# A change to a kernel

A Trainium2 kernel in raw Bass. Each change is traced through the code before it is run; then its result is given, and at the end why.

## The inputs

From the reference program:

~~~python
D_MODEL = 1024
BATCH = 1
SEQ = 256
DEPTH = 1
MIX_WIDTH = D_MODEL
SGU_GROUPS = 4
SGU_CH = D_MODEL // 8
SGU_WIDTH = SGU_GROUPS * SGU_CH
CHUNK = 128
DIFF_HEADS = 4
DIFF_QK_DIM = D_MODEL // 16
DIFF_V_DIM = 2 * DIFF_QK_DIM
DIFF_QK_WIDTH = DIFF_HEADS * 2 * DIFF_QK_DIM
DIFF_WIDTH = DIFF_HEADS * DIFF_V_DIM
Q_BLOCK = 128
IN_WIDTH = 2 * SGU_WIDTH + 2 * DIFF_QK_WIDTH + DIFF_WIDTH
MEM_LEN = 256
MEM_HEADS = 4
MEM_HEAD_DIM = D_MODEL // MEM_HEADS
MEM_WIDTH = MEM_HEADS * MEM_HEAD_DIM
N_GROUPS = 4
EXPERTS_PER_GROUP = 8
N_EXPERTS = N_GROUPS * EXPERTS_PER_GROUP
TOP_K = 2
D_EXPERT = D_MODEL // 2
EXPERT_BLOCK = 128
RMS_EPS = 1e-6
LN_EPS = 1e-5
N_MIXERS = 2
ATT_HEADS = 8
ATT_HEAD_DIM = D_MODEL // ATT_HEADS
MOBA_BLOCK = 256
MOBA_TOPK = 3
MOBA_QUERY_CHUNK = 32
MLSTM_HEADS = 8
MLSTM_DV = D_MODEL // MLSTM_HEADS
MLSTM_DQK = MLSTM_DV // 2
MLSTM_CHUNK = 64
GATE_SOFTCAP = 15.0
D_FF = 4 * D_MODEL
N_ATTN_LAYERS = (DEPTH + N_MIXERS - 1) // N_MIXERS
def setup_inputs(seed=0):
    out = dict(first_inputs(seed))
    for name, value in second_inputs(seed + 1).items():
        if name != "x":
            out[name + "_2"] = value
    return out
def setup_inputs(seed=0):
    import zlib
    import numpy as np
    out = dict(_drawn_inputs(seed))
    spreads = {}
    factors = {'sgu_ln_b': 3.914,
     'lambda_k1': 4.558,
     'lambda_q2': 4.616,
     'norm_xq': 2.844,
     'norm_mem': 3.618,
     'b_router_group': 50.016,
     'b_router_expert': 30.916,
     'norm_ffn': 3.055}
    for name, (base, spread) in spreads.items():
        noise = np.random.default_rng([zlib.crc32(name.encode()), seed]).standard_normal(out[name].shape)
        drawn = base * np.exp(spread * noise) if base else spread * noise
        out[name] = __import__('jax').numpy.asarray(drawn.astype(out[name].dtype))
    for name, factor in factors.items():
        out[name] = (out[name] * factor).astype(out[name].dtype)
    return out
~~~

## The kernel

This version passes the check below. Parts that the changes do not touch are left out, as marked.

~~~python
import math
import concourse.bass as bass
from concourse import mybir
F32 = mybir.dt.float32
I32 = mybir.dt.int32
F32R = mybir.dt.float32r
ALU = mybir.AluOpType
ACT = mybir.ActivationFunctionType
AX = mybir.AxisListType.X
P = 128
PIECE = 4096
UNIT = PIECE // 2
RING = 9
SLOTS = 64
TILE = 8192
NEG = -1.0e30
RMS_EPS = 1e-6
LN_EPS = 1e-5
class Count:
    def __init__(self, nc, name, order):
        self.sem = nc.alloc_semaphore(name)
        self.value = {}
        self.made = 0
        for key in order:
            self.value[key] = len(self.value) + 1
    def at(self, key):
        return self.sem, self.value[key]
    def inc(self, key):
        self.made += 1
        assert self.value[key] == self.made, key
        return self.sem, 1
class Chain:
    def __init__(self, nc, name):
        self.sem = nc.alloc_semaphore(name)
        self.made = 0
    def inc(self):
        self.made += 1
        return self.sem, 1
    def last(self):
        return self.sem, self.made
class Banks:
    def __init__(self, nc, plan, prefix):
        turn, kept, self.bank = list(range(8)), {}, {}
# ... lines 44 to 59 left out
    def freed(self, name):
        return self.free[self.bank[name]].at(name)
    def inc(self, name):
        return self.free[self.bank[name]].sem, 1
    def before(self, name):
        sem, value = self.freed(name)
        return (sem, value - 1) if value > 1 else None
class Loads:
    def __init__(self, nc):
        self.nc, self.sems = nc, {}
    def inc(self, name):
        if name not in self.sems:
            self.sems[name] = self.nc.alloc_semaphore("load_" + name)
        return self.sems[name], 16
    def after(self, name, n):
        return self.inc(name)[0], 16 * n
class Handoffs:
    AHEAD = 3
    def __init__(self, nc, prefix):
        names = ("built", "gathered", "rows", "turned", "xT", "routeT", "gate_up", "silu", "hidden",
                 "hidden_turned", "hiddenT", "down", "slot_weight", "y_high", "y", "scattered")
        self.sems = {name: nc.alloc_semaphore(prefix + name) for name in names}
        for name in names:
            nc.gpsimd.sem_inc(self.sems[name], self.AHEAD)
    def at(self, name, experts):
        return self.sems[name], experts + self.AHEAD
    def inc(self, name):
        return self.sems[name], 1
# ... lines 88 to 112 left out
def build_program(nc, a, out):
    _, S, D = a["x"].shape
    NH = S // P
# ... lines 116 to 123 left out
    NE = a["b_router_expert"].shape[1]
# ... lines 125 to 134 left out
    ROOT_D = float(D) ** -0.5
    assert ROOT_D == 2.0 ** -5
    PE, DVE, SC, POOL, SP = nc.tensor, nc.vector, nc.scalar, nc.gpsimd, nc.sync
    at = -(-nc.sbuf_base // 32) * 32
    ring = nc.alloc_sbuf_tensor("ring", [P, RING * PIECE], F32)
    arena = [nc.alloc_sbuf_tensor(f"arena{i}", [P, 2048], F32) for i in range(7)]
# ... lines 141 to 145 left out
    bc = nc.alloc_sbuf_tensor("gain_rows", [P, 1024], F32)
# ... lines 147 to 150 left out
    gains = nc.alloc_sbuf_tensor("gains", [P, 6, KC], F32)
    small = nc.alloc_sbuf_tensor("small", [P, 128], F32)
# ... lines 153 to 155 left out
    banks = [nc.alloc_psum_tensor(f"bank{i}", [P, 512], F32) for i in range(8)]
    def tok(t):
        return t[:, :].rearrange("p (h n) -> p h n", h=NH)
    def chunks(t):
        return t[:, :].rearrange("p (c t) -> p c t", t=S)
    X, XN, XT = tok(arena[0]), tok(arena[1]), chunks(arena[2])
    LOW0, LOW1 = slot_at(5), slot_at(5) + TILE
    def pieces(*slots):
        return [ring[:, o:o + UNIT] for s_ in slots for o in (s_ * PIECE, s_ * PIECE + UNIT)]
# ... lines 165 to 168 left out
    lanes2, parts2 = pieces(3, 4, 5, 6), weight_parts("w2", slot_at(0))
# ... lines 170 to 189 left out
    second = {
        "v0.0": half_rows(w_qkv, 4, 0), "v0.1": half_rows(w_qkv, 4, 1), "q0": columns(w_qkv, 0),
        "k0": columns(w_qkv, 4), "q1": columns(w_qkv, 1), "k1": columns(w_qkv, 5), "q2": columns(w_qkv, 2),
        "k2": columns(w_qkv, 6), "q3": columns(w_qkv, 3), "k3": columns(w_qkv, 7), "v1.0": half_rows(w_qkv, 5, 0),
        "v1.1": half_rows(w_qkv, 5, 1), "o0": row_pair(w_o2, 0), "o1": row_pair(w_o2, 1), "o2": row_pair(w_o2, 2),
        "o3": row_pair(w_o2, 3),
    }
    for i in range(NF):
        second[f"f{i}"] = columns(w_up2, i)
    for i in range(NF):
        second[f"y{i}"] = row_pair(w_down2, i)
    order1, order2 = list(first), list(second)
# ... lines 202 to 205 left out
    lane2_sem = [nc.alloc_semaphore(f"second_lane{i}") for i in range(len(lanes2))]
    slot_sem = [nc.alloc_semaphore(f"expert_slot{i}") for i in range(RING)]
    high1 = Count(nc, "first_high", order1)
    split1 = Count(nc, "first_split", order1)
    unit1 = Count(nc, "first_multiplied", order1)
    early1 = Count(nc, "first_tokens0", [u for u in order1 if u[:2] in ("v.", "va", "ou", "vm", "om")])
    high2 = Count(nc, "second_high", order2)
    split2 = Count(nc, "second_split", order2)
    unit2 = Count(nc, "second_multiplied", order2)
    early2 = Count(nc, "second_tokens0", [u for u in order2 if u[0] in "voy"])
# ... lines 216 to 224 stand in the diff
                   + [f"memT{h}{c}" for h in range(2) for c in range(2)] + ["oT0", "oT1"]
                   + [f"{t}{h}{c}" for t in ("xqT", "fT", "pT", "eT") for h in range(2) for c in range(2)])
    t_high = Count(nc, "turned_high", [f"{t}{h}{c}" for t in ("hT", "memT", "xqT", "pT", "eT") for h in range(2)
                                       for c in range(2)])
    heads = [f"d{u}" for u in range(8)] + [f"m{h}" for h in range(MH)] + [f"a{h}" for h in range(H2)]
    scored = Count(nc, "scored", heads)
# ... lines 231 to 251 left out
    own_v = Chain(nc, "vector_steps")
    own_s = Chain(nc, "scalar_steps")
    G_MIX, G_XQ, G_MEM, G_FFN, G_PRE2, G_FFN2 = range(6)
    GAIN_NAMES = ("norm_mix", "norm_xq", "norm_mem", "norm_ffn", "norm_mix_pre_2", "norm_ffn_pre_2")
    vv = arena[5][:, 0:1024].rearrange("p (h n) -> p h n", h=NH)
    sgu_raw = arena[6][:, 0:512].rearrange("p (g s) -> p g s", g=GROUPS)
    sgu_wT = arena[5][:, 1024:1536].rearrange("p (g t) -> p g t", g=GROUPS)
    sgu_bias = arena[6][0:1, 512:1024]
    lam_rows = arena[6][:, 1024:1024 + 4 * DQK].rearrange("p (i n) -> p i n", i=4)
    lam_tmp = arena[6][:, 1024 + 4 * DQK:1024 + 6 * DQK].rearrange("p (i n) -> p i n", i=2)
    lam = small[:, 40:44]
    neg_lam = lam[:, 0:1]
    subln = small[:, 0:1]
    minus_half = small[:, 8:16]
# ... lines 266 to 270 left out
    uT = arena[3][:, 0:1024].rearrange("p (g t) -> p g t", t=S)
    v = arena[3][:, 1024:2048].rearrange("p (h n) -> p h n", h=NH)
    vg = v.rearrange("p h (g c) -> p (h g) c", g=GROUPS)
    qT = arena[4][:, 0:1024].rearrange("p (g t) -> p g t", t=S)
    kT = arena[4][:, 1024:2048].rearrange("p (g t) -> p g t", t=S)
    o_sb = [arena[5][:, o:o + 512].rearrange("p (h n) -> p h n", n=P) for o in (1536, 0)]
    gated = [t.rearrange("p (g t) -> p g t", g=GROUPS) for t in (arena[5][:, 1536:2048], arena[6][:, 1024:1536])]
    memX, kmT = tok(arena[3]), chunks(arena[3])
    vm, qmT = tok(arena[5]), chunks(arena[6])
    BN, BA = DVE.BN_STATS_DIM, DVE.BN_AGGR_DIM
    G8 = NH * GROUPS
    moments = arena[6][:, 1536:1536 + G8 * BN].rearrange("p (g s) -> p g s", s=BN)
    mean_var = arena[6][:, 1664:1664 + G8 * BA].rearrange("p (g s) -> p g s", s=BA)
# ... lines 284 to 327 left out
        bank = open_bank(plan, u)
# ... lines 329 to 358 left out
    def round_high(u, order, lanes, lane_sem, parts, high, unit):
        n = order.index(u)
        SC.wait_ge(lane_sem[n % len(lanes)], 16 * (n // len(lanes) + 1))
        if n >= 2:
            SC.wait_ge(*unit.at(order[n - 2]))
        SC.activation(parts[n % 2][0][:, :], lanes[n % len(lanes)], ACT.Copy).then_inc(*high.inc(u))
    def evacuate(plan, name, dst, scale=1.0, func=None):
        SC.activation(dst, banks[plan.bank[name]][:, :], func or ACT.Copy, scale=scale).then_inc(*plan.inc(name))
    def turned_highs(plan, tag, h, dst, gain, count_tag=None):
        for c4 in range(2):
            name = f"{count_tag or tag}{h}{c4}"
            SC.wait_ge(*turned.at(name))
            for c in range(4):
                k = 4 * c4 + c
                last = SC.activation(dst[:, k, h * P:(h + 1) * P],
                                     banks[plan.bank[f"{tag}{h}{c4}"]][:, c * P:(c + 1) * P], ACT.Copy,
                                     scale=gains[:, gain, k:k + 1])
            last.then_inc(*t_high.inc(name))
    def square_sum(src, dump, name, s):
        SC.activation(dump, src, ACT.Square, scale=ROOT_D, accum_out=s).then_inc(*squares.inc(name))
    def scale_half(tag, h, dst, src):
        SC.wait_ge(*rstd.at(f"{tag}{h}"))
        SC.activation(dst[:, h, 512:1024], src[:, h, 512:1024], ACT.Copy, scale=stat(tag, h)).then_inc(*rows_s.inc(f"{tag}{h}"))
    def take_low(u, order, lanes, parts, high, split):
        n = order.index(u)
        DVE.wait_ge(*high.at(u))
        DVE.tensor_tensor(parts[n % 2][1][:, :], lanes[n % len(lanes)], parts[n % 2][0][:, :].bitcast(F32),
                          ALU.subtract).then_inc(*split.inc(u))
    def turned_lows(plan, tag, h, dst, gain, count_tag=None):
        high, low = dst
# ... lines 389 to 397 left out
    def mean_and_scale(tag, h, dst, src):
        name, r = f"{tag}{h}", stat(tag, h)
        DVE.wait_ge(*squares.at(name))
        DVE.tensor_scalar(r, r, RMS_EPS, None, ALU.add).then_inc(*meansq.inc(name))
        DVE.wait_ge(*rstd.at(name))
        DVE.tensor_scalar(dst[:, h, 0:512], src[:, h, 0:512], r, None, ALU.mult).then_inc(*rows_v.inc(name))
    def rsqrt(name, s):
        POOL.wait_ge(*meansq.at(name))
        POOL.tensor_tensor(s, s, minus_half[:, 0:s.shape[1]], ALU.pow).then_inc(*rstd.inc(name))
    def load_first(u):
        n = order1.index(u)
        if n >= len(lanes1):
            SP.wait_ge(*split1.at(order1[n - len(lanes1)]))
# ... lines 411 to 413 left out
    def load_row(name, src):
        SP.dma_start(bc[:, :], src.partition_broadcast(P).rearrange("q l n -> q (l n)")).then_inc(*loads.inc(name))
    def first_sync():
        for h in range(NH):
            SP.dma_start(X[:, h, :], a["x"][0, h * P:(h + 1) * P, :]).then_inc(*loads.inc(f"x{h}"))
        for u in order1[0:4]:
            load_first(u)
        SP.dma_start(sgu_raw, a["sgu_w"][0].rearrange("g t s -> t g s")).then_inc(*loads.inc("sgu"))
        for half, name in enumerate(("sgu_ln_g", "sgu_ln_b")):
            SP.dma_start(bc[:, 512 * half:512 * (half + 1)],
                         a[name].rearrange("l g c -> l (g c)").partition_broadcast(P)
                         .rearrange("q l n -> q (l n)")).then_inc(*loads.inc("sgu"))
        SP.dma_start(sgu_bias, a["sgu_b"].rearrange("l g c -> l (g c)")).then_inc(*loads.inc("sgu"))
# ... lines 427 to 429 left out
        SP.dma_start(subln, a["diff_subln"].rearrange("l (p o) -> p (l o)", o=1)).then_inc(*loads.inc("lambda"))
        for u in order1[4:8]:
            load_first(u)
        for i in (G_XQ, G_MEM, G_FFN, G_PRE2, G_FFN2):
            SP.dma_start(gains[:, i, :], a[GAIN_NAMES[i]]).then_inc(*loads.inc("gains"))
        for u in order1[8:29]:
            load_first(u)
        SP.wait_ge(*vgain.at(1))
        SP.wait_ge(*rows_v.at("mem1"))
        SP.wait_ge(*rows_s.at("mem1"))
        load_row("norm_final", a["norm_final"].rearrange("(l n) -> l n", l=1))
        load_first(order1[29])
        for n in range(2):
            w = (6 + 3 * n) % RING
            for i, src in enumerate((w_gate, w_up, w_down)):
                SP.wait_ge(*split1.at(order1[len(order1) - len(lanes1) + 2 * (3 * n + i) + 1]))
                dst = ring[:, (w + i) * PIECE:(w + i + 1) * PIECE]
                SP.dma_start(dst.rearrange("p (c n) -> p c n", n=D) if src is w_down else dst,
                             src[n]).then_inc(slot_sem[w + i], 16)
        SP.wait_ge(*unit1.at("om3"))
    def first_gpsimd():
        POOL.memset(ident[:, :], 0.0).then_inc(*consts.inc("zero"))
        POOL.memset(ones[:, :], 1.0).then_inc(*consts.inc("ones"))
        POOL.memset(minus_half, -0.5).then_inc(*consts.inc("half"))
        POOL.wait_ge(*consts.at("zero"))
        POOL.affine_select(out=ident[:, :], in_=ident[:, :], compare_op=ALU.not_equal, fill=1.0, base=0,
                           pattern=[[-1, P]], channel_multiplier=1).then_inc(*consts.inc("ident"))
        POOL.iota(alibi[:, :], pattern=[[1, S]], base=-P, channel_multiplier=-1,
                  allow_small_or_imprecise_dtypes=True).then_inc(*consts.inc("dist"))
        POOL.wait_ge(*consts.at("dist"))
        POOL.affine_select(out=alibi[:, :], in_=alibi[:, :], compare_op=ALU.is_ge, fill=NEG, base=P,
                           pattern=[[-1, S]], channel_multiplier=1).then_inc(*consts.inc("alibi"))
# ... lines 462 to 466 left out
        for n in range(NH):
            POOL.wait_ge(*vnorm.at(n))
            if n == 0:
                POOL.wait_ge(*loads.after("sgu", 4))
            POOL.tensor_tensor(v[:, n, :], v[:, n, :], bc[:, 0:512], ALU.mult).then_inc(*vgain.inc(f"m{n}"))
            POOL.wait_ge(*vgain.at(f"m{n}"))
            POOL.tensor_tensor(v[:, n, :], v[:, n, :], bc[:, 512:1024], ALU.add).then_inc(*vgain.inc(n))
        POOL.wait_ge(*bank1.freed("sguw"))
        POOL.affine_select(out=sgu_wT, in_=sgu_wT, compare_op=ALU.is_ge, fill=0.0, base=0,
                           pattern=[[0, GROUPS], [1, P]], channel_multiplier=-1).then_inc(*masked.inc("sguw"))
# ... lines 477 to 482 left out
        POOL.wait_ge(*applied.at("m3"))
        POOL.memset(tri, 1.0).then_inc(*consts.inc("tri1"))
        POOL.wait_ge(*consts.at("tri1"))
        POOL.affine_select(out=tri, in_=tri, compare_op=ALU.is_gt, fill=0.0, base=0, pattern=[[1, P]],
                           channel_multiplier=-1).then_inc(*consts.inc("tri"))
        POOL.iota(rank, pattern=[[-1, NE]], base=NE, channel_multiplier=0,
                  allow_small_or_imprecise_dtypes=True).then_inc(*consts.inc("rank"))
        rsqrt("ffn0", stat("ffn", 0))
        rsqrt("ffn1", stat("ffn", 1))
    def first_tensor():
# ... lines 493 to 569 left out
        def mem_apply(h):
            pT = scratch(h).rearrange("p (k q) -> p k q", q=S)
# ... lines 572 to 591 left out
        PE.wait_ge(*loads.after("sgu", 4))
        bank = open_bank(bank1, "sguw")
# ... lines 594 to 666 left out
        bank = open_bank(bank1, "logits")
# ... lines 668 to 681 left out
        bank = open_bank(bank1, "ranks")
# ... lines 683 to 688 left out
    def first_scalar():
        def high(u):
            round_high(u, order1, lanes1, lane1_sem, parts1, high1, unit1)
        def feature_out(u, dst, scale=1.0, func=None):
            SC.wait_ge(*unit1.at(u))
            evacuate(bank1, u, dst, scale, func)
        def diff_exp(u):
# ... lines 696 to 700 left out
            for i in range(2):
                last = SC.activation(sc[:, i, :], sc[:, i, :], ACT.Exp, bias=st[:, 2 + i:3 + i],
                                     accum_out=st[:, 4 + i:5 + i])
# ... lines 704 to 713 left out
        def mem_exp(h):
# ... lines 715 to 718 left out
            for qb in range(NH):
                last = SC.activation(sc[:, qb, :], s_ps[:, qb, :], ACT.Exp, bias=st[:, 2 + qb:3 + qb], scale=MSCALE,
                                     accum_out=st[:, 4 + qb:5 + qb])
# ... lines 722 to 733 left out
        SC.activation(small[:, 120:121], ones[:, 0:1], ACT.Square).then_inc(*own_s.inc())
# ... lines 735 to 801 left out
        for qb in range(NH):
            SC.wait_ge(*turned.at(f"oT{qb}"))
            SC.activation(mixedT[0][:, 4:8, qb * P:(qb + 1) * P],
                          banks[bank1.bank[f"oT{qb}"]][:, :].rearrange("p (h t) -> p h t", t=P), ACT.Copy,
                          scale=small[:, 1:2]).then_inc(*o_high.inc(qb))
# ... lines 807 to 875 left out
    def first_vector():
        def low(u):
            take_low(u, order1, lanes1, parts1, high1, split1)
        def diff_soft_a(u):
# ... lines 880 to 888 left out
            for i, name in enumerate((f"s{u}a", f"s{u}b")):
                DVE.scalar_tensor_tensor(out=sc[:, i, :], in0=alibi[:, S - nk:S], scalar=slopes[h],
                                         in1=banks[bank1.bank[name]][:, 0:nk], op0=ALU.mult,
                                         op1=ALU.add).then_inc(*bank1.inc(name))
# ... lines 893 to 897 left out
        def diff_soft_b(u):
# ... lines 899 to 906 left out
            DVE.scalar_tensor_tensor(out=sc[:, 0, :], in0=sc[:, 0, :], scalar=st[:, 6:7], in1=sc[:, 1, :],
                                     op0=ALU.mult, op1=ALU.add).then_inc(*softened.inc(f"d{u}"))
        def o_norm(qb):
# ... lines 910 to 915 left out
            DVE.tensor_reduce(ost, osq, AX, ALU.add).then_inc(*bank1.inc(f"O{qb}"))
            DVE.wait_ge(*bank1.freed(f"O{qb}"))
            DVE.tensor_scalar(ost, ost, 1.0 / P, RMS_EPS, ALU.mult, ALU.add).then_inc(*meansq.inc(f"o{qb}"))
            DVE.wait_ge(*rstd.at(f"o{qb}"))
# ... lines 920 to 940 left out
        def add_to_x(tag):
            for h in range(NH):
                DVE.wait_ge(*(early1 if h == 0 else unit1).at(f"{tag}3"))
                for j in range(2):
                    xs = X[:, h, 512 * j:512 * (j + 1)]
                    name = f"{tag}.{h}.{j}"
                    DVE.tensor_tensor(xs, banks[bank1.bank[name]][:, :], xs, ALU.add).then_inc(*bank1.inc(name))
# ... lines 948 to 964 left out
        DVE.tensor_scalar(var, mean_var[:, :, 1], LN_EPS, None, ALU.add).then_inc(*meansq.inc("sgu"))
        low("q0")
        DVE.wait_ge(*rstd.at("sgu"))
# ... lines 968 to 977 left out
        DVE.tensor_reduce(lam[:, 0:2], lam_tmp, AX, ALU.add).then_inc(*lam_done.inc("sums"))
# ... lines 979 to 981 left out
        DVE.tensor_scalar(lam[:, 0:1], lam[:, 0:1], -LAMBDA_INIT, None, ALU.add).then_inc(*lam_done.inc("neg"))
        DVE.tensor_scalar(small[:, 1:2], subln, 1.0 - LAMBDA_INIT, None, ALU.mult).then_inc(*lam_done.inc("subln"))
# ... lines 984 to 1070 left out
    def choose_experts():
# ... lines 1072 to 1090 left out
        DVE.memset(pos[:, :, NE:NE + 1], -1.0).then_inc(*own_v.inc())
        DVE.memset(wts[:, :, NE:NE + 1], 0.0).then_inc(*own_v.inc())
        DVE.wait_ge(*logits_mm.at("logits"))
        DVE.wait_ge(*consts.at("rank"))
        DVE.tensor_tensor(logits, banks[bank1.bank["logits"]][:, 0:128].rearrange("p (h n) -> p h n", h=NH)[:, :, 0:NR],
                          rb.unsqueeze(1).to_broadcast([P, NH, NR]), ALU.add).then_inc(*bank1.inc("logits"))
# ... lines 1097 to 1104 left out
        DVE.tensor_reduce(gate_g, eg, AX, ALU.add).then_inc(*own_v.inc())
# ... lines 1106 to 1112 left out
        for h in range(NH):
            DVE.tensor_reduce(el[:, h, :], tmp[:, h, :].rearrange("p (g e) -> p e g", g=NG), AX, ALU.add).then_inc(*own_v.inc())
# ... lines 1115 to 1120 left out
        DVE.scalar_tensor_tensor(out=el2, in0=hot1, scalar=-3.0e38, in1=el, op0=ALU.mult, op1=ALU.add).then_inc(*own_v.inc())
# ... lines 1122 to 1128 left out
        DVE.tensor_scalar(den, e2, 1.0, None, ALU.add).then_inc(*own_v.inc())
        first_max_d(hot2, EPG)
        DVE.reciprocal(den, den).then_inc(*chosen.inc("den"))
        DVE.tensor_tensor(asel, hot1, hot2, ALU.add).then_inc(*own_v.inc())
# ... lines 1133 to 1143 left out
        DVE.tensor_tensor(wsel, wsel, el2, ALU.add).then_inc(*own_v.inc())
        DVE.wait_ge(*own_v.last())
        over_groups(wts[:, 0, 0:NE], wsel, 0).then_inc(*own_v.inc())
        over_groups(wts[:, 1, 0:NE], wsel, 1).then_inc(*own_v.inc())
# ... lines 1148 to 1150 left out
        DVE.tensor_scalar(place, ranks[:, 0:2 * NE].rearrange("p (h n) -> p h n", h=NH), 1.0, None, ALU.add).then_inc(*own_v.inc())
# ... lines 1152 to 1154 left out
        DVE.tensor_scalar(place, place, -1.0, None, ALU.add).then_inc(*own_v.inc())
        DVE.tensor_reduce(den[:, 0, :], ranks[:, 2 * NE:3 * NE], AX, ALU.max).then_inc(*bank1.inc("ranks"))
# ... lines 1157 to 1164 left out
    ACC = banks[0:4]
    GATH, GU, DN, MISC = banks[4:8]
    NGU = 2 * DE // JT
    NY = D // JT
    ROWS = arena[4][:, 0:512]
    XTE = arena[4][:, 512:1024]
    SILU = arena[4][:, 1024:1024 + DE // JT]
    HID = arena[4][:, 1280:1280 + DE // JT]
    HT = arena[4][:, 1536:2048]
    YS = [rounded("y_high", 512, arena_at + 5 * TILE), rounded("y_low", 512, arena_at + 3 * TILE)]
    SLOT_WEIGHT = arena[3][:, 1024:1027]
    ONEHOT = arena[5][:, 512:512 + 3 * NH * SLOTS].rearrange("p (j h s) -> p j h s", j=3, h=NH)
    ROUTE = arena[5][:, 1024:1024 + 3 * NH * P].rearrange("p (j h s) -> p j h s", j=3, h=NH)
    ROUTET = rounded("routeT", 3 * NH * P, arena_at + 6 * TILE)[:, :].rearrange("p (j h t) -> p j h t", j=3, h=NH)
    SP_IOTA = arena[6][:, 1024:1024 + P]
    hn = XN.rearrange("t h (c p) -> t h c p", p=P)
# ... lines 1181 to 1202 left out
    def gate_up(q, n, w):
        PE.wait_ge(*q.at("xT", n + 1))
        PE.wait_ge(*q.at("hidden", n))
        wgu = ring[:, w * PIECE:(w + 2) * PIECE].rearrange("p (m c n) -> p m c n", m=2, c=KC)
        for k in range(KC):
            o = (k % CPT) * P + (k // CPT) * SLOTS
            for t in range(JT):
                last = PE.matmul(GU[t * SLOTS:(t + 1) * SLOTS, 0:NGU], XTE[:, o:o + SLOTS],
                                 wgu[:, :, k, t * (DE // JT):(t + 1) * (DE // JT)], start=k == 0, stop=k == KC - 1,
                                 tile_position=(0, t * SLOTS), skip_group_check=True)
        last.then_inc(*q.inc("gate_up"))
    def turn_hidden(q, n, route_read):
        PE.wait_ge(*q.at("hidden", n + 1))
        PE.wait_ge(*q.at("hiddenT", n))
        PE.wait_ge(*q.at("routeT", route_read))
        for i in range(HCH):
            last = PE.transpose(MISC[:, 256 + i * P:256 + (i + 1) * P], HID[:, i * P:(i + 1) * P], ident[:, :])
        last.then_inc(*q.inc("hidden_turned"))
# ... lines 1221 to 1227 stand in the diff
                last = PE.matmul(DN[t * SLOTS:(t + 1) * SLOTS, 0:NY], HT[:, o:o + SLOTS],
                                 wd[:, k, t * NY:(t + 1) * NY], start=k == 0, stop=k == K4 - 1,
                                 tile_position=(0, t * SLOTS), skip_group_check=True)
        last.then_inc(*q.inc("down"))
    def scatter(q, n, j, h, signal):
        PE.wait_ge(*q.at("y", n + 1))
# ... lines 1234 to 1246 left out
    def silu_out(q, n):
        SC.wait_ge(*q.at("gate_up", n + 1))
        SC.wait_ge(*q.at("hidden", n))
        SC.activation(SILU, GU[:, 0:DE // JT], ACT.Silu).then_inc(*q.inc("silu"))
    def hiddenT_out(q, n):
        SC.wait_ge(*q.at("hidden_turned", n + 1))
        SC.wait_ge(*q.at("down", n))
        SC.activation(HT[:, 0:HCH * P], MISC[:, 256:256 + HCH * P], ACT.Copy).then_inc(*q.inc("hiddenT"))
    def y_high_out(q, n, j):
        SC.wait_ge(*q.at("down", n + 1))
        SC.wait_ge(*q.at("scattered", n))
        SC.wait_ge(*q.at("slot_weight", n + 1))
        SC.activation(YS[0][:, :], DN[:, 0:NY], ACT.Copy, scale=SLOT_WEIGHT[:, j:j + 1]).then_inc(*q.inc("y_high"))
# ... lines 1260 to 1274 left out
    def routeT_out(q, n, j, scattered):
        DVE.wait_ge(*q.at("turned", n + 1))
        DVE.wait_ge(*q.at("scattered", scattered))
        DVE.tensor_reduce(SLOT_WEIGHT[:, j:j + 1], MISC[:, 0:NH * P], AX, ALU.add).then_inc(*q.inc("slot_weight"))
        DVE.tensor_scalar(ROUTET[:, j, :, :].rearrange("p h t -> p (h t)"), MISC[:, 0:NH * P], 0.0, None,
                          ALU.is_gt).then_inc(*q.inc("routeT"))
    def hidden_out(q, n):
        DVE.wait_ge(*q.at("silu", n + 1))
        DVE.wait_ge(*q.at("hidden_turned", n))
        DVE.tensor_tensor(HID, GU[:, DE // JT:NGU], SILU, ALU.mult).then_inc(*q.inc("hidden"))
    def y_low_out(q, n, j):
# ... lines 1286 to 1299 stand in the diff
    q = Handoffs(nc, "moe_")
    def tensor_step(n, n0, i, more=True, scatter_prev=True):
        w, j = slots_of(n0), n0 % 3
        if more:
            gather(q, n + 1, (j + 1) % 3)
        for part in (0, 1):
            PE.wait_ge(slot_sem[w + part], 16 * (n0 // 3 + 1) + 16 * i)
        gate_up(q, n, w)
        if more:
            turn_rows(q, n + 1, (j + 1) % 3, n)
        if scatter_prev:
            scatter(q, n - 1, (j + 2) % 3, 0, False)
        turn_hidden(q, n, n + 2 if more else n + 1)
# ... lines 1313 to 1319 stand in the diff
        silu_out(q, n)
        hiddenT_out(q, n)
        y_high_out(q, n, n0 % 3)
    def vector_step(n, n0, more=True):
        j = n0 % 3
        if more:
            build(q, n + 2, (j + 2) % 3, iota, n)
        hidden_out(q, n)
        if more:
            routeT_out(q, n + 1, (j + 1) % 3, n - 1)
            xT_out(q, n + 1)
        y_low_out(q, n, j)
# ... lines 1332 to 1348 left out
    scalar_step(0, 0)
    vector_step(0, 0)
    ROUNDS = (NE - 2) // 3
    assert NE == 2 + 3 * ROUNDS
    with nc.Fori(0, ROUNDS) as i:
# ... lines 1354 to 1367 stand in the diff
    spill = nc.values_load(spill_flag[0:1, 0:1], min_val=0, max_val=1)
    scatter(q, NE - 1, (NE - 1) % 3, 0, False)
    scatter(q, NE - 1, (NE - 1) % 3, 1, True)
# ... lines 1371 to 1390 stand in the diff
        rows_out(sq, n)
        silu_out(sq, n)
        hiddenT_out(sq, n)
        y_high_out(sq, n, 0)
    def spill_vector(e, n):
        build(sq, e, 0, SP_IOTA, n)
        xT_out(sq, n)
        routeT_out(sq, n, 0, n)
        hidden_out(sq, n)
        y_low_out(sq, n, 0)
    with nc.If(spill > 0):
        for engine in engines:
            engine.wait_ge(*q.at("scattered", NE))
        for m in range(passes):
            if m:
                DVE.wait_ge(*sq.at("built", m * NE))
            DVE.tensor_scalar(SP_IOTA, iota[:, :], float(SLOTS * (m + 1)), None, ALU.add).then_inc(spill_iota_sem, 1)
            DVE.wait_ge(spill_iota_sem, m + 1)
            with nc.Fori(0, NE) as e:
                n = e + m * NE
# ... lines 1411 to 1414 left out
        for engine in engines:
            engine.wait_ge(*sq.at("scattered", passes * NE))
    bank2 = Banks(nc, SECOND_BANKS, "second_")
    xT2 = [chunks(rounded("xT_high", 2048, arena_at + 2 * TILE)), chunks(rounded("xT_low", 2048, slot_at(2)))]
    o_parts = [chunks(rounded("o_high", 2048, arena_at + 6 * TILE)), chunks(rounded("o_low", 2048, slot_at(2) + TILE))]
    hidden_parts = [rounded("hidden_high", 8192, arena_at + 3 * TILE), rounded("hidden_low", 8192, slot_at(7))]
    hid = [t[:, :].rearrange("p (f t) -> p f t", t=S) for t in hidden_parts]
    q2T, k2T, v2 = chunks(arena[3]), chunks(arena[4]), tok(arena[5])
    part_sq = Count(nc, "part_squares", [f"{t}{h}{j}" for t in ("z", "a", "y") for h in range(NH) for j in range(2)])
    relu_done = Count(nc, "relu", range(NF))
    sq_high = Count(nc, "squared_high", range(NF))
# ... lines 1426 to 1447 stand in the diff
            load_second(u)
        SP.wait_ge(*added.at("a11"))
        load_row("ffn_post", a["norm_ffn_post_2"])
        for u in order2[25:]:
            load_second(u)
        for h in range(NH):
            for j in range(2):
                o = slice(512 * j, 512 * (j + 1))
                SP.wait_ge(*added.at(f"y{h}{j}"))
                SP.dma_start(out[0, h * P:(h + 1) * P, o], X[:, h, o]).then_inc(stored, 16)
# ... lines 1458 to 1465 stand in the diff
        rsqrt("pre1", stat("pre", 1))
        rsqrt("y0", small[:, 16:17])
        rsqrt("y1", small[:, 18:19])
    def second_tensor():
        def f(u, x, ready=()):
            features(u, bank2, split2, unit2, parts2, order2, x, ready)
        def r(u, x, into, first_row, n_rows, closing, ready=None):
            rows(u, bank2, split2, unit2, early2, parts2, order2, x, into, first_row, n_rows, closing, ready)
# ... lines 1474 to 1497 left out
        def own_apply(h):
            pT = scratch(h)
# ... lines 1500 to 1504 left out
            hd = slice(h * DH2, (h + 1) * DH2)
            PE.matmul(bank[:, 0:S], v2[:, 0, hd], pT[:, 0:S], start=True, stop=False)
            PE.matmul(bank[:, P:S], v2[:, 1, hd], pT[:, S:S + P], start=False, stop=True).then_inc(*applied.inc(f"a{h}"))
# ... lines 1508 to 1510 left out
        turn(bank2, "pT", [(rows_v.at(f"p{h}"),) for h in range(NH)])
        open_pair("v0")
        for half in range(2):
            r(f"v0.{half}", xT2, [["v0.0"], ["v0.1"]], 4 * half, 4, half == 1,
              [bank2.freed(f"pT{h}{half}") for h in range(NH)])
        f("q0", xT2)
        f("k0", xT2)
        f("q1", xT2)
        f("k1", xT2)
        own_scores(0)
        f("q2", xT2)
        own_scores(1)
        f("k2", xT2)
        own_scores(2)
        own_turn(0)
        f("q3", xT2)
# ... lines 1527 to 1529 left out
        f("k3", xT2)
# ... lines 1531 to 1534 left out
        r("v1.0", xT2, [["v1.0"], ["v1.1"]], 0, 4, False)
# ... lines 1536 to 1538 left out
        r("v1.1", xT2, [["v1.0"], ["v1.1"]], 4, 4, True)
# ... lines 1540 to 1556 left out
        turn(bank2, "fT", [(rows_v.at(f"pre{h}"), rows_s.at(f"pre{h}")) for h in range(NH)], "eT")
        PE.wait_ge(*bank2.freed("fT00"))
        PE.wait_ge(*bank2.freed("fT01"))
        for i in range(NF):
            f(f"f{i}", xT2, ("fT10", "fT11") if i == 0 else ())
        for i in range(NF):
            PE.wait_ge(*sq_low.at(i))
            out_rows("y", hid, i, NF)
    def second_scalar():
        def high(u):
            round_high(u, order2, lanes2, lane2_sem, parts2, high2, unit2)
        def part_squares(tag, h, names):
            s = small[:, 16 + 2 * h:18 + 2 * h]
            for j in range(2):
                SC.activation(tok(arena[2])[:, h, 512 * j:512 * (j + 1)], banks[bank2.bank[names[j]]][:, :], ACT.Square,
                              scale=ROOT_D, accum_out=s[:, j:j + 1]).then_inc(*part_sq.inc(f"{tag}{h}{j}"))
        def feature_out(u, dst, scale=1.0):
            SC.wait_ge(*unit2.at(u))
            evacuate(bank2, u, dst, scale)
        def own_exp(h):
            sc = scratch(h).rearrange("p (q k) -> p q k", q=NH)
            st = stats(h)
            SC.wait_ge(*negmax.at(f"a{h}"))
            for qb in range(NH):
                nk = (qb + 1) * P
                last = SC.activation(sc[:, qb, 0:nk], sc[:, qb, 0:nk], ACT.Exp, bias=st[:, 2 + qb:3 + qb],
                                     accum_out=st[:, 4 + qb:5 + qb])
            last.then_inc(*exped.inc(f"a{h}"))
        def own_turn_out(h):
            SC.wait_ge(*probs_turned.at(f"a{h}"))
            SC.activation(scratch(h)[:, 0:3 * P], banks[bank2.bank[f"t{h}"]][:, 0:3 * P], ACT.Copy).then_inc(*bank2.inc(f"t{h}"))
        def own_out(h):
            SC.wait_ge(*applied.at(f"a{h}"))
            SC.activation(o_parts[0][:, h, :], banks[bank2.bank[f"a{h}"]][:, 0:S], ACT.Copy).then_inc(*head_high.inc(f"a{h}"))
        def relu(i):
            SC.wait_ge(*unit2.at(f"f{i}"))
            SC.activation(scratch(2 * (i % 2)), banks[bank2.bank[f"f{i}"]][:, :], ACT.Relu).then_inc(*relu_done.inc(i))
# ... lines 1594 to 1613 stand in the diff
        high("q1")
        feature_out("k0", flat(k2T[:, 0:2, :]))
        high("k1")
        feature_out("q1", flat(q2T[:, 2:4, :]), float(DH2) ** -0.5)
        high("q2")
        feature_out("k1", flat(k2T[:, 2:4, :]))
# ... lines 1620 to 1641 left out
        high("o0")
# ... lines 1643 to 1645 left out
        high("o1")
# ... lines 1647 to 1658 left out
        part_squares("a", 0, ["o.0.0", "o.0.1"])
        SC.wait_ge(*unit2.at("o3"))
        part_squares("a", 1, ["o.1.0", "o.1.1"])
        for h in range(NH):
            SC.wait_ge(*added.at(f"a{h}1"))
            square_sum(X[:, h, :], XN[:, h, :], f"pre{h}", stat("pre", h))
            scale_half("pre", h, XN, X)
        turned_highs(bank2, "fT", 0, xT2[0], G_FFN2, "eT")
        turned_highs(bank2, "fT", 1, xT2[0], G_FFN2, "eT")
# ... lines 1668 to 1679 left out
        part_squares("y", 0, ["y.0.0", "y.0.1"])
        SC.wait_ge(*unit2.at(f"y{NF - 1}"))
        part_squares("y", 1, ["y.1.0", "y.1.1"])
    def second_vector():
        def low(u):
            take_low(u, order2, lanes2, parts2, high2, split2)
        def gained(tag, into, h, names):
            s = small[:, 16 + 2 * h:18 + 2 * h]
            for j in range(2):
                o = slice(512 * j, 512 * (j + 1))
                DVE.wait_ge(*part_sq.at(f"{tag}{h}{j}"))
                DVE.tensor_tensor(into[:, h, o], banks[bank2.bank[names[j]]][:, :], bc[:, o],
                                  ALU.mult).then_inc(*bank2.inc(names[j]))
            DVE.tensor_scalar(s[:, 0:1], s[:, 0:1], s[:, 1:2], RMS_EPS, ALU.add, ALU.add).then_inc(*meansq.inc(f"{tag}{h}"))
        def own_soft_a(h):
            sc = scratch(h).rearrange("p (q k) -> p q k", q=NH)
            s_ps = banks[bank2.bank[f"s{h}"]][:, :].rearrange("p (q k) -> p q k", q=NH)
            st = stats(h)
            DVE.wait_ge(*scored.at(f"a{h}"))
            if h >= NSETS:
                DVE.wait_ge(*applied.at(f"a{h - NSETS}"))
            for qb in range(NH):
                nk = (qb + 1) * P
                last = DVE.scalar_tensor_tensor(out=sc[:, qb, 0:nk], in0=alibi[:, S - nk:S], scalar=slopes2[h],
                                                in1=s_ps[:, qb, 0:nk], op0=ALU.mult, op1=ALU.add)
# ... lines 1705 to 1721 left out
        def own_low(h):
            DVE.wait_ge(*head_high.at(f"a{h}"))
            DVE.tensor_tensor(o_parts[1][:, h, :], banks[bank2.bank[f"a{h}"]][:, 0:S], o_parts[0][:, h, :].bitcast(F32),
                              ALU.subtract).then_inc(*bank2.inc(f"a{h}"))
        def add_post(tag, h):
            DVE.wait_ge(*rstd.at(f"{tag}{h}"))
            for j in range(2):
                o = slice(512 * j, 512 * (j + 1))
                DVE.scalar_tensor_tensor(out=X[:, h, o], in0=XN[:, h, o], scalar=small[:, 16 + 2 * h:17 + 2 * h],
                                         in1=X[:, h, o], op0=ALU.mult, op1=ALU.add).then_inc(*added.inc(f"{tag}{h}{j}"))
        def value_out(j, h):
            DVE.wait_ge(*(early2 if h == 0 else unit2).at(f"v{j}.1"))
            DVE.tensor_scalar(v2[:, h, 512 * j:512 * (j + 1)], banks[bank2.bank[f"v{j}.{h}"]][:, :], 1.0, None,
                              ALU.mult).then_inc(*bank2.inc(f"v{j}.{h}"))
        def squared(i):
            DVE.wait_ge(*relu_done.at(i))
            DVE.tensor_tensor(scratch(2 * (i % 2) + 1), banks[bank2.bank[f"f{i}"]][:, :], scratch(2 * (i % 2)),
                              ALU.mult).then_inc(*bank2.inc(f"f{i}"))
        def squared_low(i):
            DVE.wait_ge(*sq_high.at(i))
            o = slice(512 * i, 512 * (i + 1))
# ... lines 1743 to 1763 stand in the diff
        low("k0")
        low("q1")
        low("k1")
        low("q2")
        low("k2")
        own_soft_a(0)
# ... lines 1770 to 1787 left out
        low("o0")
# ... lines 1789 to 1793 left out
        low("o1")
# ... lines 1795 to 1806 left out
        gained("a", XN, 0, ["o.0.0", "o.0.1"])
        add_post("a", 0)
        gained("a", XN, 1, ["o.1.0", "o.1.1"])
        add_post("a", 1)
        mean_and_scale("pre", 0, XN, X)
        mean_and_scale("pre", 1, XN, X)
        turned_lows(bank2, "fT", 0, xT2, G_FFN2, "eT")
        turned_lows(bank2, "fT", 1, xT2, G_FFN2, "eT")
# ... lines 1815 to 1860 left out
~~~

## The check

Each version is built for the chip and then run in the instruction-level simulator with its race detector on. The run must end, and the outputs must be finite and agree with the reference within bounds. A version can fail by a data race, a semaphore race, a deadlock, NaN or inf, wrong values, a read of memory that it has not written, or a refusal by the build. The simulator fills memory that was never written with NaN and refuses most reads of bytes that still belong to an earlier tile.

## Change 1, to the kernel above

~~~diff
--- before.py
+++ after.py
@@ -216,9 +216,10 @@
     bank1 = Banks(nc, FIRST_BANKS, "first_")
     consts = Count(nc, "constants", ("zero", "ones", "half", "ident", "dist", "alibi", "iota", "tri1", "tri", "rank"))
     squares = Count(nc, "squares", ("h0", "h1", "mem0", "mem1", "xq0", "xq1", "ffn0", "ffn1", "z0", "z1", "pre0", "pre1"))
-    meansq = Count(nc, "mean_square", ("h0", "h1", "sgu", "mem0", "mem1", "o0", "o1", "xq0", "xq1", "ffn0", "ffn1", "z0",
-                                       "p0", "z1", "p1", "a0", "a1", "pre0", "pre1", "y0", "y1"))
-    rstd = Count(nc, "rstd", list(meansq.value))
+    meansq = Count(nc, "mean_square", ("h0", "h1", "sgu", "mem0", "mem1", "o0", "o1", "xq0", "xq1", "ffn0", "ffn1",
+                                       "p0", "p1", "a0", "a1", "pre0", "pre1", "y0", "y1"))
+    rstd = Count(nc, "rstd", ("h0", "h1", "sgu", "mem0", "mem1", "o0", "o1", "xq0", "xq1", "ffn0", "ffn1", "p0", "z0", "p1",
+                              "z1", "a0", "a1", "pre0", "pre1", "y0", "y1"))
     rows_v = Count(nc, "scaled_rows_v", ("h0", "h1", "mem0", "mem1", "xq0", "xq1", "ffn0", "ffn1", "p0", "p1", "pre0", "pre1"))
     rows_s = Count(nc, "scaled_rows_s", ("h0", "h1", "mem0", "mem1", "xq0", "xq1", "ffn0", "ffn1", "x0", "x1", "pre0", "pre1"))
     turned = Count(nc, "turned", [f"{t}{h}{c}" for t in ("hT",) for h in range(2) for c in range(2)] + ["sguw"]
@@ -1221,7 +1222,7 @@
     def down(q, n, w):
         PE.wait_ge(*q.at("hiddenT", n + 1))
         PE.wait_ge(*q.at("y", n))
-        wd = ring[:, (w + 2) * PIECE:(w + 3) * PIECE].rearrange("p (c n) -> p c n", n=D)
+        wd = ring[:, w * PIECE:(w + 1) * PIECE].rearrange("p (c n) -> p c n", n=D)
         for k in range(K4):
             o = (k % HCH) * P + (k // HCH) * SLOTS
             for t in range(JT):
@@ -1286,14 +1287,14 @@
         DVE.wait_ge(*q.at("y_high", n + 1))
         DVE.scalar_tensor_tensor(out=YS[1][:, :], in0=DN[:, 0:NY], scalar=SLOT_WEIGHT[:, j:j + 1],
                                  in1=YS[0][:, :].bitcast(F32), op0=ALU.mult, op1=ALU.subtract).then_inc(*q.inc("y"))
-    def expert_loads(q, e, n, w, sems, gate_up_read=None):
+    def expert_loads(q, e, n, w, w_dn, sems, gate_up_read=None):
         if gate_up_read is not None:
             SP.wait_ge(*q.at("gate_up", gate_up_read))
         for i, src in enumerate((w_gate, w_up)):
             SP.dma_start(ring[:, (w + i) * PIECE:(w + i + 1) * PIECE],
                          src[bass.ds(e, 1), :, :].rearrange("o p n -> (o p) n")).then_inc(sems[i], 16)
         SP.wait_ge(*q.at("down", n))
-        SP.dma_start(ring[:, (w + 2) * PIECE:(w + 3) * PIECE].rearrange("p (c n) -> p c n", n=D),
+        SP.dma_start(ring[:, w_dn * PIECE:(w_dn + 1) * PIECE].rearrange("p (c n) -> p c n", n=D),
                      w_down[bass.ds(e, 1), :, :, :].rearrange("o p c n -> (o p) c n")).then_inc(sems[2], 16)
     def slots_of(n):
         return (6 + 3 * n) % RING
@@ -1313,7 +1314,7 @@
         if scatter_prev:
             scatter(q, n - 1, (j + 2) % 3, 1, True)
         PE.wait_ge(slot_sem[w + 2], 16 * (n0 // 3 + 1) + 16 * i)
-        down(q, n, w)
+        down(q, n, w + 2)
     def scalar_step(n, n0, more=True):
         if more:
             rows_out(q, n + 1)
@@ -1354,14 +1355,34 @@
         for j in range(3):
             n2 = i * 3 + (2 + j)
             w2 = slots_of(2 + j)
-            expert_loads(q, n2, n2 - 2, w2, [slot_sem[w2 + s_] for s_ in range(3)], n2 - 2)
+            expert_loads(q, n2, n2 - 2, w2, w2 + 2, [slot_sem[w2 + s_] for s_ in range(3)], n2 - 2)
             n1 = i * 3 + (1 + j)
             tensor_step(n1, 1 + j, i)
             scalar_step(n1, 1 + j)
             vector_step(n1, 1 + j)
     tensor_step(NE - 1, NE - 1, 0, more=False)
-    scalar_step(NE - 1, NE - 1, more=False)
-    vector_step(NE - 1, NE - 1, more=False)
+    silu_out(q, NE - 1)
+    hiddenT_out(q, NE - 1)
+    round_high("v0.0", order2, lanes2, lane2_sem, parts2, high2, unit2)
+    y_high_out(q, NE - 1, (NE - 1) % 3)
+    round_high("v0.1", order2, lanes2, lane2_sem, parts2, high2, unit2)
+    hidden_out(q, NE - 1)
+    take_low("v0.0", order2, lanes2, parts2, high2, split2)
+    y_low_out(q, NE - 1, (NE - 1) % 3)
+    def load_second(u):
+        n = order2.index(u)
+        if n >= len(lanes2):
+            SP.wait_ge(*split2.at(order2[n - len(lanes2)]))
+        c = second[u].shape[1]
+        SP.dma_start(lanes2[n % len(lanes2)].rearrange("p (c n) -> p c n", c=c),
+                     second[u]).then_inc(lane2_sem[n % len(lanes2)], 16)
+    SP.wait_ge(*q.at("gate_up", NE - 2))
+    SP.wait_ge(*q.at("down", NE - 2))
+    for u in order2[0:6]:
+        load_second(u)
+    SP.wait_ge(*q.at("gate_up", NE - 1))
+    for u in order2[6:8]:
+        load_second(u)
     engines = (PE, DVE, SC, POOL, SP)
     for engine in engines:
         engine.wait_ge(*routed.at("routed"))
@@ -1371,20 +1392,20 @@
     sq = Handoffs(nc, "spill_")
     spill_sem = [nc.alloc_semaphore(f"spill_weights{i}") for i in range(3)]
     spill_iota_sem = nc.alloc_semaphore("spill_iota")
-    SPILL_W = 3
+    SPILL_GATE, SPILL_DOWN = 7, 2
     passes = S // SLOTS - 1
     def spill_sync(e, n):
         SP.wait_ge(*sq.at("down", n))
-        expert_loads(sq, e, n, SPILL_W, spill_sem)
+        expert_loads(sq, e, n, SPILL_GATE, SPILL_DOWN, spill_sem)
     def spill_tensor(n):
         gather(sq, n, 0)
         turn_rows(sq, n, 0, n)
         for part in (0, 1):
             PE.wait_ge(spill_sem[part], (n + 1) * 16)
-        gate_up(sq, n, SPILL_W)
+        gate_up(sq, n, SPILL_GATE)
         turn_hidden(sq, n, n + 1)
         PE.wait_ge(spill_sem[2], (n + 1) * 16)
-        down(sq, n, SPILL_W)
+        down(sq, n, SPILL_DOWN)
         scatter(sq, n, 0, 0, False)
         scatter(sq, n, 0, 1, True)
     def spill_scalar(n):
@@ -1426,22 +1447,8 @@
     sq_low = Count(nc, "squared_low", range(NF))
     added = Count(nc, "added", [f"{t}{h}{j}" for t in ("a", "y") for h in range(NH) for j in range(2)])
     stored = nc.alloc_semaphore("stored")
-    def load_second(u):
-        n = order2.index(u)
-        if n >= len(lanes2):
-            SP.wait_ge(*split2.at(order2[n - len(lanes2)]))
-        c = second[u].shape[1]
-        SP.dma_start(lanes2[n % len(lanes2)].rearrange("p (c n) -> p c n", c=c),
-                     second[u]).then_inc(lane2_sem[n % len(lanes2)], 16)
     def second_sync():
-        for n in range(8):
-            if n % 6 == 0:
-                SP.wait_ge(*q.at("gate_up", NE - 2 + n // 6))
-            if n == 0:
-                SP.wait_ge(*q.at("down", NE - 2))
-            load_second(order2[n])
-        for u in order2[8:9]:
-            load_second(u)
+        load_second(order2[8])
         SP.wait_ge(*rows_v.at("p1"))
         load_row("mix_post", a["norm_mix_post_2"])
         for u in order2[9:25]:
@@ -1458,8 +1465,9 @@
         SP.wait_ge(stored, 16 * NH * 2)
     def second_gpsimd():
         for h in range(NH):
-            rsqrt(f"z{h}", small[:, 16 + 2 * h:17 + 2 * h])
             rsqrt(f"p{h}", small[:, 20 + h:21 + h])
+            r1 = small[:, 16 + 2 * h:17 + 2 * h]
+            POOL.tensor_tensor(r1, r1, minus_half[:, 0:1], ALU.pow).then_inc(*rstd.inc(f"z{h}"))
         rsqrt("a0", small[:, 16:17])
         rsqrt("a1", small[:, 18:19])
         rsqrt("pre0", stat("pre", 0))
@@ -1594,20 +1602,18 @@
         def squared_high(i):
             SC.wait_ge(*bank2.freed(f"f{i}"))
             SC.activation(hidden_parts[0][:, 512 * i:512 * (i + 1)], scratch(2 * (i % 2) + 1), ACT.Copy).then_inc(*sq_high.inc(i))
-        SC.wait_ge(*q.at("gate_up", NE))
-        high("v0.0")
         SC.wait_ge(*q.at("scattered", NE))
         for h in range(NH):
             part_squares("z", h, [f"z{2 * h}", f"z{2 * h + 1}"])
             SC.wait_ge(*bank2.freed(f"z{2 * h}"))
             SC.wait_ge(*bank2.freed(f"z{2 * h + 1}"))
             square_sum(X[:, h, :], XN[:, h, :], f"z{h}", small[:, 20 + h:21 + h])
-        for h in range(NH):
+        turned_highs(bank2, "pT", 0, xT2[0], G_PRE2)
+        turned_highs(bank2, "pT", 1, xT2[0], G_PRE2)
+        for h in range(NH):
+            SC.wait_ge(*rstd.at(f"z{h}"))
             SC.wait_ge(*rows_v.at(f"p{h}"))
             SC.activation(X[:, h, :], X[:, h, :], ACT.Copy, scale=small[:, 16 + 2 * h:17 + 2 * h]).then_inc(*rows_s.inc(f"x{h}"))
-        turned_highs(bank2, "pT", 0, xT2[0], G_PRE2)
-        turned_highs(bank2, "pT", 1, xT2[0], G_PRE2)
-        high("v0.1")
         high("q0")
         high("k0")
         feature_out("q0", flat(q2T[:, 0:2, :]), float(DH2) ** -0.5)
@@ -1743,21 +1749,24 @@
             DVE.tensor_tensor(hidden_parts[1][:, o], scratch(2 * (i % 2) + 1), hidden_parts[0][:, o].bitcast(F32),
                               ALU.subtract).then_inc(*sq_low.inc(i))
         DVE.wait_ge(*q.at("scattered", NE))
-        low("v0.0")
         DVE.wait_ge(*loads.after("norm_final", 1))
-        for h in range(NH):
-            r1, r2 = small[:, 16 + 2 * h:17 + 2 * h], small[:, 20 + h:21 + h]
-            gained("z", X, h, [f"z{2 * h}", f"z{2 * h + 1}"])
-            DVE.wait_ge(*rstd.at(f"z{h}"))
+        for b in range(4):
+            o = slice(512 * (b % 2), 512 * (b % 2 + 1))
+            DVE.tensor_tensor(X[:, b // 2, o], banks[b][:, :], bc[:, o], ALU.mult).then_inc(*bank2.inc(f"z{b}"))
+        for h in range(NH):
+            s1, s2 = small[:, 16 + 2 * h:18 + 2 * h], small[:, 20 + h:21 + h]
+            DVE.wait_ge(*part_sq.at(f"z{h}1"))
+            DVE.tensor_scalar(s1[:, 0:1], s1[:, 0:1], s1[:, 1:2], RMS_EPS, ALU.add, ALU.add).then_inc(*own_v.inc())
+            DVE.wait_ge(*own_v.last())
             DVE.wait_ge(*squares.at(f"z{h}"))
-            DVE.tensor_scalar(r2, r2, r1, r1, ALU.mult, ALU.mult).then_inc(*own_v.inc())
-            DVE.wait_ge(*own_v.last())
-            DVE.tensor_scalar(r2, r2, RMS_EPS, None, ALU.add).then_inc(*meansq.inc(f"p{h}"))
+            DVE.scalar_tensor_tensor(out=s2, in0=s1[:, 0:1], scalar=RMS_EPS, in1=s2, op0=ALU.mult,
+                                     op1=ALU.add).then_inc(*meansq.inc(f"p{h}"))
             DVE.wait_ge(*rstd.at(f"p{h}"))
-            DVE.tensor_scalar(XN[:, h, :], X[:, h, :], r1, r2, ALU.mult, ALU.mult).then_inc(*rows_v.inc(f"p{h}"))
+            DVE.tensor_scalar(XN[:, h, :], X[:, h, :], s2, None, ALU.mult).then_inc(*rows_v.inc(f"p{h}"))
+            if h == 0:
+                low("v0.1")
         turned_lows(bank2, "pT", 0, xT2, G_PRE2)
         turned_lows(bank2, "pT", 1, xT2, G_PRE2)
-        low("v0.1")
         low("q0")
         value_out(0, 0)
         value_out(0, 1)
~~~

### Trace

1. The hunks.
- 216: `meansq` loses "z0" and "z1"; `rstd` gets its own order with p0, z0, p1, z1.
- 1221, 1286, 1313, 1354 (first part): `down` takes the ring slot directly; `expert_loads` gains `w_dn`; callers pass `w + 2`.
- 1354 (second part): the last `scalar_step` and `vector_step` are unrolled, with `round_high` of v0.0 and v0.1 and `take_low` of v0.0 inserted; `load_second` of `order2[0:8]` moves ahead of the spill block. Touches `lanes2` (ring slots 3 to 6), `parts2` (from `slot_at(0)`), `lane2_sem`, `high2`, `split2`.
- 1371: spill weights move from slots 3, 4, 5 to slots 7, 8 and 2.
- 1426: `second_sync` starts at `order2[8]`.
- 1458: GpSimd runs `rsqrt` of p first, then `pow` on `small[:, 16 + 2h]`.
- 1594: ScalarE loses two `high` calls and a `gate_up` wait; the scaling of X moves behind `turned_highs`.
- 1743: VectorE replaces `gained("z", ...)` by four multiplies of `banks[0..3]` by `bc` into X, changes the norm arithmetic, moves `low("v0.1")`.

2. Slots. `down(q, n, w + 2)` reads `ring[:, (w+2)*PIECE:(w+3)*PIECE]`, the old range, and `w_dn = w2 + 2` loads the same. The value of NE is not printed; the inputs give 32 experts, and 2 + 3·10 = 32 fits the assert. `slots_of(31) = 99 % 9 = 0`, `slots_of(30) = 96 % 9 = 6`, `slots_of(29) = 93 % 9 = 3`. So expert 31 holds slots 0 to 2, expert 30 slots 6 to 8, expert 29 slots 3 to 5.

3. Do the moved loads overwrite weights still being read? Lanes 0 to 5 are slots 3 to 5. The loads follow `SP.wait_ge(*q.at("gate_up", NE - 2))` and `q.at("down", NE - 2)`, 30 experts done, expert 29 included. Lanes 6 and 7 are slot 6, a gate weight of expert 30, and follow `q.at("gate_up", NE - 1)`, which counts expert 30. Both groups are covered by those waits.

4. The early splits. `round_high("v0.0")` has n = 0: it waits for `lane2_sem[0] >= 16` and writes `parts2[0][0]`. `weight_parts` is left out, so the byte ranges are not known beyond the base `slot_at(0)`. Before it on ScalarE, `silu_out(q, 31)` waits `q.at("gate_up", 32)`, the wait removed in hunk 1594, so expert 31's reads of slots 0 and 1 are complete. `take_low("v0.0")` waits `high2.at("v0.0")`. `round_high("v0.1")` has n = 1, waits `lane2_sem[1] >= 16`, and follows `y_high_out`, which waits `q.at("down", 32)`; slot 2 is free by then too. Any cycle? The SyncE loads need only experts 29 and 30, which do not depend on expert 31's ScalarE work. The increments of `high2` run v0.0, v0.1, q0 and those of `split2` v0.0, v0.1, q0, as `order2` lists them.

5. Spill slots. `SPILL_GATE = 7` gives slots 7 and 8, `SPILL_DOWN = 2` slot 2; none is a lane. The block opens with every engine at `q.at("scattered", NE)`. `xT_low` at `slot_at(2)` is written only after `nc.If`. Whether `parts2` reaches slot 2 depends on the unprinted `weight_parts`.

6. Counts. VectorE increments `meansq` p0, p1, then a0, matching the new list; GpSimd increments `rstd` p0, z0, p1, z1, a0, matching too. The `pow` on r1 for h = 0 has no wait of its own, but `rsqrt("p0")` ahead of it waits `meansq.at("p0")`. That increment sits on the `scalar_tensor_tensor` that reads `s1[:, 0:1]`, issued after `DVE.wait_ge(*own_v.last())` on the write of `s1`. Write and read both precede the `pow`. The ScalarE read of r1 waits `rstd.at(f"z{h}")`. Each operand lies in SBUF, as GpSimd needs.

7. Arithmetic. With y = z·gain, m1 = mean(z²) + eps, q2 = mean(y²): the old factor is m1^-½ · (q2/m1 + eps)^-½ = (q2 + eps·m1)^-½. The new `s2 = s1 * RMS_EPS + s2` is q2 + eps·m1, raised to −½ by `rsqrt("p")`. The two agree. X is still scaled by m1^-½ afterwards, behind `rows_v.at(f"p{h}")`, so after VectorE's last read of `X[:, h, :]`. The dump of `part_squares` is `arena[2]`, where `xT_high` lives; ScalarE waits `bank2.freed` and then `turned.at`, both downstream of those squares, before `turned_highs` writes it.

8. Waits removed with `gained("z", ...)`. The old helper ran, for each j, `DVE.wait_ge(*part_sq.at(f"{tag}{h}{j}"))` before `tensor_tensor(into[:, h, o], banks[bank2.bank[names[j]]] ...)`. ScalarE's Square read of a bank therefore finished before VectorE's read began. The new loop is `for b in range(4): DVE.tensor_tensor(X[:, b // 2, o], banks[b][:, :], bc[:, o], ALU.mult)`, preceded only by `q.at("scattered", NE)` and `loads.after("norm_final", 1)`. The first `part_sq` wait comes after all four multiplies.

9. Are the two readers ordered? ScalarE: `SC.wait_ge(*q.at("scattered", NE))`, then `part_squares("z", 0, ["z0", "z1"])`, two activations over `banks[bank2.bank[names[j]]][:, :]`, with no wait inside. The plan that maps z0..z3 to banks is left out. The printed lines pair `banks[b]` with `bank2.inc(f"z{b}")`, and `ACC = banks[0:4]` holds the expert sum, so z_b is bank b; otherwise the values would be wrong. For h = 0, ScalarE reads banks 0 and 1 and VectorE reads banks 0 and 1 (b = 0, 1), all 128 partitions and 512 columns, both released by the same semaphore value, with `norm_final` loaded long before. No semaphore joins them. For h = 1, ScalarE has waited only `freed("z0")` and `freed("z1")` when it reads banks 2 and 3, while VectorE goes straight on to b = 2, 3: unordered again.

10. Is read beside read a fault? The Trainium skill, "PSUM — Partial Sum Buffer", states that two engines on one bank and quadrant at once raise `PSUM_COLLISION`, a ScalarE read with a VectorE read included, and that colliding readers mostly get wrong data. The four bank pairs of step 9 are such accesses.

11. A further effect: `bank2.freed(f"z{b}")` now fires on VectorE's read alone. TensorE's pT turn waits `rows_v.at(f"p{h}")`, which follows `part_sq.at(f"z{h}1")`; for h = 0 that covers banks 0 and 1 only. Which banks pT00 and pT01 take is not printed, so this stays open. It would come later than step 9.

12. Weighing. Slots, counts, the `pow` ordering and the arithmetic close on printed lines. The missing order between `part_squares("z", ...)` and the multiplies from `banks[b]` holds on every schedule, with or without spill, and is met right after the last scatter. The unprinted `parts2` ranges could hide an earlier race, which has the same class. The forecast is a PSUM bank conflict reported as a data race, first on bank 0; a pass would need the detector to let two unordered PSUM readers through.

Verdict before the run: it fails with a data race (chance of passing: 17 in 100).

### Result

The version failed with a data race.

~~~text
PsumBankConflict: PSUM bank conflict (core 0): DVE READ(bank0) and the earlier Activation READ(bank0) both use PSUM bank 0, partitions 0-31, and nothing orders them: the earlier instruction is Activation instruction #310 and engine DVE is only synchronized with Activation instructions through #308.
Prior Instruction I-5815 : ACT Activation wait:S[moe_scattered]>=35 out=[dt.float32@arena2_set:[[2048, 128], [1, 512]], dt.float32@small_set+16:[[128, 128], [1, 1]]] in=[dt.float32@bank0_set:[[512, 128], [1, 512]], 0, 0.03125, 0] func=ActivationFunctionType.Square  update:S[part_squares]++1
Current Instruction I-6167 : DVE TensorTensor wait:S[load_norm_final]>=16 out=[dt.float32@arena0_set:[[2048, 128], [1, 512]]] in=[dt.float32@bank0_set:[[512, 128], [1, 512]], dt.float32@gain_rows_set:[[1024, 128], [1, 512]]] op=AluOpType.mult  update:S[second_bank0_free]++1
~~~

## Trying a fix

Steps 8 and 9 found this fault. Activation instruction #310 is a Square of `part_squares("z", ...)` reading bank0, and the DVE read is the multiply from `banks[b]` with b = 0. The dropped `part_sq` wait must return before each of the four multiplies.

~~~diff
--- before.py
+++ after.py
@@ -1753,4 +1753,5 @@
         for b in range(4):
             o = slice(512 * (b % 2), 512 * (b % 2 + 1))
+            DVE.wait_ge(*part_sq.at(f"z{b // 2}{b % 2}"))
             DVE.tensor_tensor(X[:, b // 2, o], banks[b][:, :], bc[:, o], ALU.mult).then_inc(*bank2.inc(f"z{b}"))
         for h in range(NH):
~~~

Each multiply now follows the Square of its own bank, and `bank2.freed` covers both readers. The waits follow the order z00, z01, z10, z11. ScalarE needs only z0 and z1 freed before it squares banks 2 and 3, so no cycle arises, and no count changes. The remaining risk is a hidden fault around the delayed scaling of X or the spill slots, whose neighbouring lines are partly left out. Chance of passing: 85 in 100.

The patched version passed the check.

The pass confirms that the missing order was the fault; the patched version was not run on a chip. The patch cures it. It gives up the overlap of a multiply with the Square of the same bank: the multiply of bank 2 now also waits behind `square_sum` of h = 0. Making ScalarE's Squares wait for `bank2.freed` instead would keep the multiplies early, but that count would not cover the later Square when a bank is reused.

## Why change 1 failed

The rule: two engines must not access one PSUM bank and quadrant unordered, reads included. The Trainium skill, "PSUM — Partial Sum Buffer", states it. Before the change, `DVE.wait_ge(*part_sq.at(f"{tag}{h}{j}"))` inside `gained` protected each pair. By that page a chip raises `PSUM_COLLISION` when the reads overlap, and colliding readers mostly get wrong data, so a chip could be harmed too (not run).

The trace in hindsight. Steps 8 and 9 decided it. One side remark is false: step 7 calls `bank2.freed` downstream of the squares, but in the failing version, as step 11 says, it fires on VectorE's multiply alone; only `turned.at`, through `rows_v` and `part_sq`, follows the squares of its own h. The verdict did not rest on it.

Step 9 inferred z0 = bank 0 with the bank plan left out; the message confirms it (`bank0_set`, `second_bank0_free`), and `moe_scattered>=35` confirms the NE = 32 that step 2 took from the inputs. Steps 4 and 5 rested on the unprinted `weight_parts`; the patched version keeps those early loads and spill slots and passed, though the spill path may not have run. The doubt of step 11 is gone from the patched version, where `freed(f"z{b}")` again follows ScalarE's Square of that bank.

To carry over. When a helper call is replaced by inline code, list the waits that the helper held and find each, or another order that covers it, ahead of the new access. Where ScalarE and VectorE both read one PSUM bank in the same quadrant, check that a semaphore orders the two reads, even though neither writes.
